# A change to a kernel

A Trainium2 kernel in Tile for eight cores. Each change is traced through the code before it is run; then its result is given, and at the end why.

## The inputs

From the reference program:

~~~python
D_MODEL = 1024
BATCH = 1
SEQ = 2048
DEPTH = 1
CHUNK = 64
N_MIXERS = 4
HEAD_DIM = 64
MIX_WIDTH = D_MODEL
MEM_LEN = 256
X_HEADS = 4
X_WIDTH = X_HEADS * HEAD_DIM
BRANCH_WIDTH = MIX_WIDTH + X_WIDTH
SG_BLOCK = 128
SG_GROUPS = 8
SG_GROUP_CH = MIX_WIDTH // SG_GROUPS
SWA_WINDOW = 128
SWA_Q_HEADS = MIX_WIDTH // HEAD_DIM
SWA_KV_HEADS = 2
SWA_GROUP = SWA_Q_HEADS // SWA_KV_HEADS
WINDOW_CHUNKS = SWA_WINDOW // CHUNK
BAND = (WINDOW_CHUNKS + 1) * CHUNK
REL_BUCKETS = 32
REL_MAX_DIST = 128
CONV_WIDTH = 31
SHORT_CONV_WIDTH = 3
D_FF = -(-8 * D_MODEL // (3 * 256)) * 256
DEEPNORM_ALPHA = (2 * DEPTH) ** 0.25
DEEPNORM_BETA = (8 * DEPTH) ** -0.25
LN_EPS = 1e-5
NEG_INF = -1e30
N_PER_TYPE = tuple(len(range(m, DEPTH, N_MIXERS)) for m in range(N_MIXERS))
kernel_name = 'hybrid_chunk_causal_interleaved_trunk'
_first_inputs = setup_float32
_narrow_inputs = setup_float32
~~~

The reference program's inputs, by name, type and shape, before any split over the cores:

~~~text
x: bfloat16 [1, 2048, 1024]
mem: bfloat16 [1, 256, 1024]
a_w_in: bfloat16 [1, 1024, 2304]
a_v_ln_g: bfloat16 [1, 1024]
a_v_ln_b: bfloat16 [1, 1024]
a_w_s: bfloat16 [1, 8, 128, 128]
a_b_s: bfloat16 [1, 8, 128]
b_w_in: bfloat16 [0, 1024, 1536]
b_sinks: bfloat16 [0, 16]
rel_bias: bfloat16 [32, 16]
c_w_in: bfloat16 [0, 1024, 2304]
c_conv_w: bfloat16 [0, 31, 1024]
c_conv_b: bfloat16 [0, 1024]
c_ln_g: bfloat16 [0, 1024]
c_ln_b: bfloat16 [0, 1024]
d_w_in: bfloat16 [0, 1024, 3328]
d_conv_w: bfloat16 [0, 3, 1024]
w_mem_kv: bfloat16 [1, 1024, 512]
w_o: bfloat16 [1, 1280, 1024]
ln1_g: bfloat16 [1, 1024]
ln1_b: bfloat16 [1, 1024]
ffn_w_in: bfloat16 [1, 1024, 5632]
ffn_w_down: bfloat16 [1, 2816, 1024]
ln2_g: bfloat16 [1, 1024]
ln2_b: bfloat16 [1, 1024]
~~~

## The kernel

This version passes the check below.

~~~python
import concourse.bass as bass
import concourse.tile as tile
from concourse import mybir
from concourse.libnrt import PhysicalAddress, logical_to_physical_core_id
from concourse.masks import make_identity
from concourse.replica_groups import get_dma_mask_from_physical
F32 = mybir.dt.float32
F32R = mybir.dt.float32r
BF16 = mybir.dt.bfloat16
AF = mybir.ActivationFunctionType
OP = mybir.AluOpType
AX = mybir.AxisListType
P = 128
ALPHA = 2.0 ** 0.25
EPS = 1e-5
GROUPS = [list(range(8))]
KT = 8
NF = 22
DFF = 2816
J0 = 6
NWARM = 5
PIECES = [(0, 64), (64, 64), (128, 64), (192, 32), (224, 32)]
def input_shard_spec():
    return {
        "x": (None, ("core_a", "core_b", "hbm"), None),
        "mem": (None, "core_a", None),
        "w_mem_kv": (None, None, ("core_b", "hbm")),
    }
def kernel(tc, ins, outs):
    nc = tc.nc
    out = outs[0]
    x, mem = ins["x"], ins["mem"]
    w_in = ins["a_w_in"][0].rearrange("(k p) n -> p k n", p=P)
    w_kv = ins["w_mem_kv"][0].rearrange("(p k) n -> p k n", p=P)
    w_o = ins["w_o"][0].rearrange("(k p) n -> p k n", p=P)
    w_f = ins["ffn_w_in"][0].rearrange("(k p) n -> p k n", p=P)
    w_d = ins["ffn_w_down"][0].rearrange("(k p) n -> p k n", p=P)
    with (
        tc.tile_pool(name="const", bufs=1) as cp,
        tc.tile_pool(name="act", bufs=1) as ap,
        tc.tile_pool(name="tmp", bufs=2) as tp,
        tc.tile_pool(name="wts", bufs=14) as wp,
        tc.tile_pool(name="mm", bufs=4, space=bass.MemoryType.PSUM) as pp,
        tc.tile_pool(name="acc", bufs=4, space=bass.MemoryType.PSUM) as pacc,
        tc.manual_schedule(),
    ):
        def wslot(name):
            return wp.tile([P, KT, 256], BF16, name=name, tag="w")
        def ps(shape, dt=F32, name="ps"):
            return pp.tile(shape, dt, name=name, tag="mm")
        def pa(shape, dt=F32, name="pa"):
            return pacc.tile(shape, dt, name=name, tag="acc")
        ident = cp.tile([P, P], BF16, name="ident")
        make_identity(nc, ident[:])
        ones = cp.tile([P, 512], BF16, name="ones")
        nc.vector.memset(ones[:], 1.0)
        mhalf = cp.tile([P, 1], F32, name="mhalf")
        nc.vector.memset(mhalf[:], -0.5)
        eps = cp.tile([P, 1], F32, name="eps")
        nc.vector.memset(eps[:], EPS)
        scr = cp.tile([P, 1], F32, name="scr")
        def preload(func):
            nc.scalar.activation(out=scr[:], in_=eps[:], func=func)
        preload(AF.Gelu_apprx_tanh)
        def load_in(c, parts=1):
            w = wslot(f"win{c}")
            n = KT // parts
            for i in range(parts):
                nc.sync.dma_start(out=w[:, i * n:(i + 1) * n, :], in_=w_in[:, i * n:(i + 1) * n, c * 256:(c + 1) * 256])
            return lambda k: w[:, k, :]
        x_sb = [ap.tile([P, 1024], BF16, name=f"x{t}") for t in range(2)]
        mem_sb = ap.tile([P, 1024], BF16, name="mem_sb")
        wkv_sb = ap.tile([P, KT, P], BF16, name="wkv_sb")
        ws_sb = ap.tile([P, 8, P], BF16, name="ws_sb")
        vgb = cp.tile([16, P], BF16, name="vgb")
        l1 = cp.tile([16, P], BF16, name="l1")
        bs_bc = cp.tile([P, 8, P], BF16, name="bs_bc")
        bc = {nm: cp.tile([P, 1024], BF16, name=nm + "_bc") for nm in ("ln1_g", "ln1_b")}
        bp = {(nm, w): cp.tile([P, w], BF16, name=f"{nm}_bp{w}") for nm in ("ln2_g", "ln2_b") for w in (512, 256)}
        def load_bc(nm):
            nc.sync.dma_start(out=bc[nm][:], in_=ins[nm][0:1, :].to_broadcast([P, 1024]))
        win = {}
        for t in range(2):
            nc.sync.dma_start(out=x_sb[t][:], in_=x[0, t * P:(t + 1) * P, :])
        win[4] = load_in(4, 2)
        win[5] = load_in(5, 2)
        nc.sync.dma_start(out=mem_sb[:], in_=mem[0])
        nc.sync.dma_start(out=vgb[0:8, :], in_=ins["a_v_ln_g"][0].rearrange("(g c) -> g c", c=P))
        nc.sync.dma_start(out=vgb[8:16, :], in_=ins["a_v_ln_b"][0].rearrange("(g c) -> g c", c=P))
        nc.sync.dma_start(out=wkv_sb[:], in_=w_kv)
        win[6] = load_in(6, 2)
        win[7] = load_in(7)
        nc.sync.dma_start(out=ws_sb[:], in_=ins["a_w_s"][0].rearrange("g (a r) j -> (g a) r j", r=8))
        warm = ps([P, 512], name="warm")
        for _ in range(NWARM):
            nc.tensor.matmul(warm[:], ones[:, 0:P], ones[:], start=True, stop=True)
        def transpose_rows(src, dst, cols):
            for h in range(2):
                tps = ps([P, 4, P], BF16, name="tps")
                for k in range(4):
                    nc.tensor.transpose(tps[:, k, :], src[:, 4 * h + k, :], ident[:])
                if h == 0:
                    nc.vector.tensor_copy(dst[h][:, :, cols], tps[:])
                else:
                    nc.scalar.copy(dst[h][:, :, cols], tps[:])
        def pair_tile(shape, name):
            return [ap.tile(shape, BF16, name=f"{name}{h}") for h in range(2)]
        def rstd_pool(mv):
            ve = tp.tile([P, 1], F32, name="ve", tag="ve")
            nc.gpsimd.tensor_scalar(out=ve[:], in0=mv[:, 1:2], scalar1=EPS, scalar2=None, op0=OP.add)
            rs = tp.tile([P, 1], F32, name="rs", tag="rs")
            nc.gpsimd.tensor_tensor(out=rs[:], in0=ve[:], in1=mhalf[:], op=OP.pow)
            return rs
        def aggr(st):
            mv = tp.tile([P, 2], F32, name="mv", tag="mv")
            nc.vector.bn_aggr(out=mv[:], in_=st[:].rearrange("p a b -> p (a b)"))
            return mv
        xT = pair_tile([P, 4, 256], "xT")
        z = [ap.tile([P, 1024], F32, name=f"z{t}", tag=f"ze{t}") for t in range(2)]
        def xTs(k, s):
            return xT[k // 4][:, k % 4, s]
        def rows(t):
            return slice(t * P, (t + 1) * P)
        def v_mm(pv, c, t, ks):
            for k in ks:
                nc.tensor.matmul(pv[:], xTs(k, rows(t)), win[4 + c](k), start=(k == 0), stop=(k == KT - 1))
        def v_gelu(pv, c, t):
            nc.scalar.activation(out=z[t][:, c * 256:(c + 1) * 256], in_=pv[:], func=AF.Gelu_apprx_tanh)
        def v_chunk(c, mid=None):
            pvs = [pa([P, 256], name="pv") for _ in range(2)]
            for ks in (range(0, 4), range(4, 8)) if c in (0, 2) else (range(8),):
                for t in range(2):
                    v_mm(pvs[t], c, t, ks)
                    if t == 0 and mid is not None:
                        mid()
            for t in range(2):
                v_gelu(pvs[t], c, t)
        for t in range(2):
            transpose_rows(x_sb[t][:].rearrange("p (k c) -> p k c", k=KT), xT, rows(t))
        v_chunk(0)
        memT = pair_tile([P, 4, P], "memT")
        v_chunk(1, lambda: transpose_rows(mem_sb[:].rearrange("p (c k) -> p k c", k=KT), memT, slice(0, P)))
        win[8] = load_in(8)
        win[0] = load_in(0)
        win[1] = load_in(1)
        nc.sync.dma_start(out=bs_bc[:], in_=ins["a_b_s"][:].rearrange("o g i -> o (g i)").to_broadcast([P, 1024]).rearrange("p (g i) -> p g i", g=8))
        for c in range(2, 4):
            win[c] = load_in(c)
        nc.sync.dma_start(out=l1[0:8, :], in_=ins["ln1_g"][0].rearrange("(g c) -> g c", c=P))
        nc.sync.dma_start(out=l1[8:16, :], in_=ins["ln1_b"][0].rearrange("(g c) -> g c", c=P))
        wo = []
        for c in range(5):
            w = wslot(f"wo{c}")
            v = w[:].rearrange("p a b -> p (a b)").rearrange("p (a b) -> p a b", a=2)
            nc.sync.dma_start(out=v, in_=w_o[:, 2 * c:2 * c + 2, :])
            wo.append(v)
        load_bc("ln1_g")
        load_bc("ln1_b")
        wf = {}
        for c in range(11):
            for half in range(2):
                w = wslot(f"wf{c}_{half}")
                nc.sync.dma_start(out=w[:], in_=w_f[:, :, half * DFF + c * 256: half * DFF + (c + 1) * 256])
                wf[c, half] = w
        wd = []
        for c in range(11):
            w = wslot(f"wd{c}")
            v = w[:].rearrange("p a b -> p (a b)").rearrange("p (a b) -> p a b", a=2)
            nc.sync.dma_start(out=v, in_=w_d[:, 2 * c:2 * c + 2, :])
            wd.append(v)
        for (nm, w), tile_ in bp.items():
            n = P * w // 1024
            for i in range(1024 // w):
                nc.sync.dma_start(out=tile_[n * i:n * i + n, :], in_=ins[nm][0:1, w * i:w * i + w].to_broadcast([n, w]))
        stv = [tp.tile([P, 2, 6], F32, name=f"stv{t}", tag=f"stv{t}") for t in range(2)]
        pkv = ps([P, P], name="pkv")
        for k in range(KT):
            nc.tensor.matmul(pkv[:], wkv_sb[:, k, :], memT[k // 4][:, k % 4, :], start=(k == 0), stop=(k == KT - 1))
        kvT = ap.tile([P, P], F32, name="kvT")
        nc.vector.tensor_copy(kvT[:], pkv[:])
        kvg = ap.tile([P, 8, P], F32, name="kvg")
        with tc.collective(replica_groups=GROUPS, shared_outs=[kvg[:]], sems=1) as cc:
            (recv,) = cc.sems
            inc = cc.remote_dma_broadcast_einops(kvg[:], kvT[:], remote_sem=recv, repeat="R p f -> S p R f")
            cc.wait_inc(recv, inc, acquire=[kvg[:]])
        for t in range(2):
            nc.vector.bn_stats(out=stv[t][:, 0, :], in_=z[t][:, 0:512])
        v_chunk(2)
        v_chunk(3)
        pcol = ps([P, 16], BF16, name="pcol")
        nc.tensor.transpose(pcol[:], vgb[:], ident[0:16, 0:16])
        vcol = cp.tile([P, 16], F32, name="vcol")
        nc.vector.tensor_copy(vcol[:], pcol[:])
        wT = ap.tile([P, 8, P], BF16, name="wT")
        wps = ps([P, 8, P], BF16, name="wps")
        for r in range(8):
            nc.tensor.transpose(wps[:, r, :], ws_sb[:, r, :], ident[:])
        nc.scalar.copy(wT[:].rearrange("j g (a r) -> j (g a) r", r=8), wps[:].rearrange("j r q -> j q r"))
        nc.gpsimd.memset(wT[64:128, :, 0:64], 0.0)
        zn = [ap.tile([P, 1024], BF16, name=f"zn{t}") for t in range(2)]
        mvs, rss = [], []
        for t in range(2):
            nc.vector.bn_stats(out=stv[t][:, 1, :], in_=z[t][:, 512:1024])
            mvs.append(aggr(stv[t]))
            rss.append(rstd_pool(mvs[t]))
        qT = ap.tile([P, 2, 256], F32R, name="qT")
        pq = ps([P, 2, 256], name="pq")
        T = ap.tile([P, 8, P], F32, name="T")
        for j in range(2):
            for k in range(KT):
                nc.tensor.matmul(pq[:, j, :], win[8](k)[:, j * P:(j + 1) * P], xTs(k, slice(0, 256)), start=(k == 0), stop=(k == KT - 1))
            pw = ps([P, 4, P], name="pw")
            nc.tensor.matmul(pw[:], ones[:, 0:P], wT[:, 4 * j:4 * j + 4, :], start=True, stop=True)
            for g in range(4 * j, 4 * j + 4):
                nc.scalar.activation(out=T[:, g, :], in_=pw[:, g % 4, :], func=AF.Identity, scale=vcol[:, 8 + g:9 + g])
        for t in range(2):
            nc.vector.tensor_scalar(out=zn[t][:], in0=z[t][:], scalar1=mvs[t][:, 0:1], scalar2=rss[t][:], op0=OP.subtract, op1=OP.mult)
        nc.vector.tensor_scalar(out=qT[:], in0=pq[:], scalar1=0.125, scalar2=None, op0=OP.mult)
        for hh in range(2):
            gs = slice(4 * hh, 4 * hh + 4)
            nc.gpsimd.tensor_tensor(out=T[:, gs, :], in0=T[:, gs, :], in1=bs_bc[:, gs, :], op=OP.add)
        uT = [ap.tile([P, 2, 256], BF16, name=f"uT{c}") for c in range(4)]
        br = [ap.tile([P, 2, 256], BF16, name=f"br{c}") for c in range(4)]
        bra = [ap.tile([P, 256], BF16, name=f"bra{j}") for j in range(2)]
        def u_mm(c, halves=(0, 1), pu=None):
            if pu is None:
                pu = pa([P, 2, 256], name="pu")
            for s in halves:
                for k in range(KT):
                    nc.tensor.matmul(pu[:, s, :], win[c](k)[:, s * P:(s + 1) * P], xTs(k, slice(0, 256)), start=(k == 0), stop=(k == KT - 1))
            return pu
        def u_gelu(c, pu):
            nc.scalar.activation(out=uT[c][:], in_=pu[:], func=AF.Gelu_apprx_tanh)
        def mix_mm(c):
            psv = ps([P, 2, 256], name="psv")
            for s in range(2):
                g = 2 * c + s
                for t in range(2):
                    nc.tensor.matmul(psv[:, s, rows(t)], zn[t][:, g * P:(g + 1) * P], wT[:, g, :], start=True, stop=True)
            return psv
        def mix_dve(c, psv):
            mt = tp.tile([P, 2, 256], F32, name="mt", tag="mt")
            for s in range(2):
                g = 2 * c + s
                nc.vector.scalar_tensor_tensor(out=mt[:, s, :].rearrange("p (a i) -> p a i", a=2), in0=psv[:, s, :].rearrange("p (a i) -> p a i", a=2), scalar=vcol[:, g:g + 1], in1=T[:, g:g + 1, :].to_broadcast([P, 2, P]), op0=OP.mult, op1=OP.add)
            nc.gpsimd.tensor_tensor(out=br[c][:], in0=mt[:], in1=uT[c][:], op=OP.mult)
        kT = ap.tile([P, 2, 2, P], F32R, name="kT")
        vT = ap.tile([P, 2, 2, P], BF16, name="vT")
        kvg_v = kvg[:].rearrange("p (a c) m -> p c a m", a=2)
        e = [ap.tile([P, 4, 256], F32, name=f"e{t}", tag=f"ze{t}") for t in range(2)]
        p = [[ap.tile([P, 2, 256], BF16, name=f"p{t}{par}", tag=f"pn{t}{par}") for par in range(2)] for t in range(2)]
        sm = [tp.tile([P, 4], F32, name=f"sm{t}", tag=f"sm{t}") for t in range(2)]
        nmx = [tp.tile([P, 4], F32, name=f"nmx{t}", tag=f"nmx{t}") for t in range(2)]
        def scores(t):
            pscs = [ps([P, 2, 256], name="psc") for _ in range(2)]
            for j in range(2):
                for par in range(2):
                    b0 = 64 * par
                    nc.tensor.matmul(pscs[par][:, j, :], qT[b0:b0 + 64, j, rows(t)], kT[b0:b0 + 64, j].rearrange("p a m -> p (a m)"), start=True, stop=True)
            return pscs
        def score_max(t, pscs):
            for par in range(2):
                nc.vector.reduce_max(out=nmx[t][:, 2 * par:2 * par + 2], in_=pscs[par][:], axis=AX.X, negate=True)
        def exps(t, pscs):
            for par in range(2):
                for j in range(2):
                    i = 2 * par + j
                    nc.scalar.activation(out=e[t][:, i, :], in_=pscs[par][:, j, :], func=AF.Exp, bias=nmx[t][:, i:i + 1], accum_out=sm[t][:, i:i + 1])
        def softmax_norm(t):
            ri = tp.tile([P, 4], F32, name="ri", tag="ri")
            nc.vector.reciprocal(out=ri[:], in_=sm[t][:])
            for i in range(4):
                nc.vector.tensor_scalar(out=p[t][i // 2][:, i % 2, :], in0=e[t][:, i, :], scalar1=ri[:, i:i + 1], scalar2=None, op0=OP.mult)
        pT = [ap.tile([P, 2, 2, 256], BF16, name=f"pT{par}") for par in range(2)]
        V = ap.tile([P, 2, 2, P], BF16, name="V")
        def p_transpose(t):
            for par in range(2):
                ptp = ps([P, 2, 2, P], BF16, name="ptp")
                for j in range(2):
                    for mc in range(2):
                        nc.tensor.transpose(ptp[:, j, mc, :], p[t][par][:, j, mc * P:(mc + 1) * P], ident[:])
                if par == 0:
                    nc.vector.tensor_copy(pT[par][:, :, :, rows(t)], ptp[:])
                else:
                    nc.scalar.copy(pT[par][:, :, :, rows(t)], ptp[:])
        def attn_out(j):
            pat = ps([P, 256], name="pat")
            for mc in range(2):
                for par in range(2):
                    nc.tensor.matmul(pat[64 * par:64 * par + 64, :], V[:, mc, j, 64 * par:64 * par + 64], pT[par][:, j, mc, :], start=(mc == 0), stop=(mc == 1))
            if j == 0:
                nc.vector.tensor_copy(bra[j][:], pat[:])
            else:
                nc.scalar.copy(bra[j][:], pat[:])
        pus = {}
        pus[0] = u_mm(0)
        u_gelu(0, pus[0])
        for c in range(2):
            psv = mix_mm(c)
            if c == 0:
                mix_dve(0, psv)
        pus[1] = u_mm(1)
        u_gelu(1, pus[1])
        preload(AF.Exp)
        mix_dve(1, psv)
        nc.vector.tensor_copy(kT[:], kvg_v[:, 0:2])
        scs = [scores(t) for t in range(2)]
        for t in range(2):
            score_max(t, scs[t])
            exps(t, scs[t])
        pus[2] = u_mm(2)
        nc.vector.tensor_copy(vT[:], kvg_v[:, 2:4])
        softmax_norm(0)
        u_gelu(2, pus[2])
        pus[3] = u_mm(3)
        u_gelu(3, pus[3])
        preload(AF.Silu)
        pvt = ps([P, 2, 2, P], BF16, name="pvt")
        for j in range(2):
            for a in range(2):
                nc.tensor.transpose(pvt[:, a, j, :], vT[:, j, a, :], ident[:])
        nc.vector.tensor_copy(V[:], pvt[:])
        mix_dve(2, mix_mm(2))
        softmax_norm(1)
        mix_dve(3, mix_mm(3))
        ya = [[None, None], [None, None]]
        KORD = list(range(10))
        def wo_mm(t, hh, ks):
            if ya[t][hh] is None:
                ya[t][hh] = pa([P, 512], name=f"ya{t}{hh}")
            for kt in ks:
                l = br[kt // 2][:, kt % 2, rows(t)] if kt < 8 else bra[kt - 8][:, rows(t)]
                nc.tensor.matmul(ya[t][hh][:], l, wo[kt // 2][:, kt % 2, hh * 512:(hh + 1) * 512], start=(kt == KORD[0]), stop=(kt == KORD[-1]))
        wo_mm(0, 0, KORD[:4])
        p_transpose(0)
        p_transpose(1)
        wo_mm(0, 1, KORD[:4])
        attn_out(0)
        attn_out(1)
        pcol2 = ps([P, 16], BF16, name="pcol2")
        nc.tensor.transpose(pcol2[:], l1[:], ident[0:16, 0:16])
        l1col = cp.tile([P, 16], F32, name="l1col")
        nc.vector.tensor_copy(l1col[:], pcol2[:])
        x1T = pair_tile([P, 4, 256], "x1T")
        n1 = [[ap.tile([P, 512], BF16, name=f"n1_{t}{hh}", tag=f"pn{t}{hh}") for hh in range(2)] for t in range(2)]
        r2 = [ap.tile([P, 1024], F32, name=f"r2_{t}", tag=f"ze{t}") for t in range(2)]
        def ytile(hh):
            return tp.tile([P, 512], F32, name="y", tag=f"y{hh}")
        st1 = [tp.tile([P, 2, 6], F32, name=f"st1_{t}", tag=f"st1_{t}") for t in range(2)]
        y1 = [[ytile(hh) for hh in range(2)] for t in range(2)]
        ln1mv = [None, None]
        def halves(hh):
            return slice(hh * 512, (hh + 1) * 512)
        def ln1_half(t, hh):
            nc.vector.scalar_tensor_tensor(out=y1[t][hh][:], in0=x_sb[t][:, halves(hh)], scalar=ALPHA, in1=ya[t][hh][:], op0=OP.mult, op1=OP.add)
            nc.vector.bn_stats(out=st1[t][:, hh, :], in_=y1[t][hh][:])
            if hh == 1:
                mv = aggr(st1[t])
                ln1mv[t] = (mv, rstd_pool(mv))
        def ln1_apply(t):
            mv, rs = ln1mv[t]
            for hh in range(2):
                nc.vector.tensor_scalar(out=n1[t][hh][:], in0=y1[t][hh][:], scalar1=mv[:, 0:1], scalar2=rs[:], op0=OP.subtract, op1=OP.mult)
        def x1_transpose(t, hhs=(0, 1)):
            for hh in hhs:
                tps = ps([P, 4, P], BF16, name="tps1")
                for k in range(4):
                    nc.tensor.transpose(tps[:, k, :], n1[t][hh][:, k * P:(k + 1) * P], ident[:])
                for k in range(4):
                    o_ = x1T[hh][:, k, rows(t)]
                    kk = 4 * hh + k
                    if hh == 0:
                        nc.vector.tensor_scalar(out=o_, in0=tps[:, k, :], scalar1=l1col[:, kk:kk + 1], scalar2=l1col[:, 8 + kk:9 + kk], op0=OP.mult, op1=OP.add)
                    else:
                        nc.scalar.activation(out=o_, in_=tps[:, k, :], func=AF.Identity, scale=l1col[:, kk:kk + 1], bias=l1col[:, 8 + kk:9 + kk])
        def residual(t):
            for hh in range(2):
                nc.gpsimd.tensor_tensor(out=r2[t][:, halves(hh)], in0=n1[t][hh][:], in1=bc["ln1_g"][:, halves(hh)], op=OP.mult)
            nc.gpsimd.tensor_tensor(out=r2[t][:], in0=r2[t][:], in1=bc["ln1_b"][:], op=OP.add)
        hT = ap.tile([P, NF, 256], BF16, name="hT")
        FK = [0, 4, 1, 5, 2, 6, 3, 7]
        def ffn_in(f, c0, n):
            c, s = f // 2, f % 2
            pf = ps([P, 2, n], name="pf")
            for half in range(2):
                for k in FK:
                    nc.tensor.matmul(pf[:, half, :], wf[c, half][:, k, s * P:(s + 1) * P], x1T[k // 4][:, k % 4, c0:c0 + n], start=(k == FK[0]), stop=(k == FK[-1]))
            sl = tp.tile([P, n], F32, name="sl", tag="sl")
            nc.scalar.activation(out=sl[:], in_=pf[:, 0, :], func=AF.Silu)
            nc.vector.tensor_tensor(out=hT[:, f, c0:c0 + n], in0=sl[:], in1=pf[:, 1, :], op=OP.mult)
        wo_mm(0, 0, KORD[4:])
        ln1_half(0, 0)
        wo_mm(0, 1, KORD[4:])
        ln1_half(0, 1)
        wo_mm(1, 0, KORD)
        wo_mm(1, 1, KORD[:4])
        ln1_apply(0)
        x1_transpose(0, (0,))
        ln1_half(1, 0)
        wo_mm(1, 1, KORD[4:6])
        x1_transpose(0, (1,))
        wo_mm(1, 1, KORD[6:])
        ln1_half(1, 1)
        ffn_in(0, 0, P)
        ffn_in(1, 0, P)
        ln1_apply(1)
        ffn_in(2, 0, P)
        ffn_in(3, 0, P)
        x1_transpose(1)
        for f in range(4, J0):
            ffn_in(f, 0, P)
        residual(0)
        residual(1)
        def width(j):
            return 1024 * PIECES[j][1] // P
        r2p = [ap.tile([P, width(j)], F32, name=f"r2p{j}") for j in range(len(PIECES))]
        def move_residual(j):
            r0, n = PIECES[j]
            w = width(j)
            for i in range(P // n):
                nc.scalar.dma_start(out=r2p[j][n * i:n * i + n, :], in_=r2[r0 // P][r0 % P:r0 % P + n, w * i:w * i + w])
        for f in range(J0):
            ffn_in(f, P, P)
        for f in range(J0, NF):
            ffn_in(f, 0, 256)
            if 10 <= f < 10 + len(PIECES):
                move_residual(f - 10)
        preload(AF.Sqrt)
        ev = [ap.tile([P, 8, width(j)], BF16, name=f"ev{j}") for j in range(len(PIECES))]
        def out_view(j, i):
            r0, n = PIECES[j]
            w = width(j)
            return out[0].rearrange("(r q) d -> q r d", r=8)[r0:r0 + n, :, w * i:w * i + w]
        def rstd_act(mv):
            sd = tp.tile([P, 1], F32, name="sd", tag="sd")
            nc.scalar.activation(out=sd[:], in_=mv[:, 1:2], func=AF.Sqrt, bias=eps[:])
            rs = tp.tile([P, 1], F32, name="rs2", tag="rs2")
            nc.vector.reciprocal(out=rs[:], in_=sd[:])
            return rs
        def down_piece(j):
            r0, n = PIECES[j]
            w = width(j)
            nt = P // n
            yd = pa([P, w], name="yd")
            for f in range(NF):
                for i in range(nt):
                    nc.tensor.matmul(yd[n * i:n * i + n, :], hT[:, f, r0:r0 + n], wd[f // 2][:, f % 2, w * i:w * i + w], start=(f == 0), stop=(f == NF - 1))
            y = tp.tile([P, w], F32, name="yp", tag="yp")
            nc.vector.scalar_tensor_tensor(out=y[:], in0=r2p[j][:], scalar=ALPHA, in1=yd[:], op0=OP.mult, op1=OP.add)
            sx = tp.tile([P, nt, 6], F32, name="sx", tag=f"sx{nt}")
            nc.vector.bn_stats(out=sx[:, 0, :], in_=y[:])
            for i in range(2):
                nc.vector.tensor_copy(sx[64 * i:64 * i + 64, 1, :], sx[64 - 64 * i:P - 64 * i, 0, :])
            if nt == 4:
                for i in range(4):
                    o_ = 32 * (i ^ 1)
                    nc.vector.tensor_copy(sx[32 * i:32 * i + 32, 2:4, :], sx[o_:o_ + 32, 0:2, :])
            mv = aggr(sx)
            nc.vector.scalar_tensor_tensor(out=y[:], in0=y[:], scalar=mv[:, 0:1], in1=bp["ln2_g", w][:], op0=OP.subtract, op1=OP.mult)
            rs = rstd_act(mv)
            nc.vector.scalar_tensor_tensor(out=ev[j][:, 0, :], in0=y[:], scalar=rs[:], in1=bp["ln2_b", w][:], op0=OP.mult, op1=OP.add)
        with tc.collective(replica_groups=GROUPS, shared_outs=[b[:] for b in ev], sems=len(PIECES)) as cc:
            for j in range(len(PIECES)):
                down_piece(j)
            for arm in tc.SwitchCoreId([mybir.EngineType.Pool, mybir.EngineType.SP], n=256):
                r = arm.logical % 8
                base = arm.logical - r
                dst = PhysicalAddress.from_phys(logical_to_physical_core_id(base, arm.node_id_4), node_id=arm.node_id_4)
                if r == 0:
                    n = 0
                    for q in range(1, 8):
                        src = logical_to_physical_core_id(base + q, arm.node_id_4)
                        n += get_dma_mask_from_physical(src, dst.phys).bit_count()
                    cc.wait_entry_barrier(synchronizes=[])
                    for j, (r0, nr) in enumerate(PIECES):
                        cc.wait_inc(cc.sems[j], n, acquire=[ev[j][:]])
                        for i in range(P // nr):
                            nc.sync.dma_start(out=out_view(j, i), in_=ev[j][nr * i:nr * i + nr])
                else:
                    for j in range(len(PIECES)):
                        cc.remote_dma(ev[j][:, r, :], ev[j][:, 0, :], remote_sem=cc.sems[j], pid=dst.pnc, routing_id=dst.rid,
                                      dma_engine_mask=get_dma_mask_from_physical(arm.pa.phys, dst.phys))
~~~

## The check

Each version is built for the chip and then run in the instruction-level simulator with its race detector on. The run must end, and the outputs must be finite and agree with the reference within bounds. A version can fail by a data race, a semaphore race, a deadlock, NaN or inf, wrong values, a read of memory that it has not written, or a refusal by the build. The simulator fills memory that was never written with NaN and refuses most reads of bytes that still belong to an earlier tile. Tile gives a tile its slot at its first write; tiles of one tag take their slots in the order in which the code first writes them, while other ready work may be reordered; a deadlock over slots is found when the kernel is built. The race detector takes semaphore waits and drains, with what follows from them, as order. Queue order serves between TensorE's matmuls and transposes, except in the row-tile case below; on another engine it does not order a compute instruction's write after an earlier compute instruction's read, whatever the distance. It also counts as data races, when nothing orders them, two engines on one PSUM bank and 32-partition quadrant, reads included; two matmuls from different row tiles of one tiling mode into one bank and quadrant; and two Pool instructions in which different Q7 cores both read or both write the same 16 partitions, the cores being counted from each operand's start partition. A wait on an engine's compute instruction covers its earlier compute instructions. Most reads of SBUF or PSUM bytes last written under another tensor's name are refused, padding included.

## Change 1, to the kernel above

~~~diff
--- before.py
+++ after.py
@@ -58,6 +58,8 @@
         nc.vector.memset(mhalf[:], -0.5)
         eps = cp.tile([P, 1], F32, name="eps")
         nc.vector.memset(eps[:], EPS)
+        ident_a = cp.tile([P, P], F32R, name="ident_a")
+        nc.vector.tensor_scalar(out=ident_a[:], in0=ident[:], scalar1=ALPHA, scalar2=None, op0=OP.mult)
         scr = cp.tile([P, 1], F32, name="scr")
         def preload(func):
             nc.scalar.activation(out=scr[:], in_=eps[:], func=func)
@@ -209,6 +211,7 @@
         for j in range(2):
             for k in range(KT):
                 nc.tensor.matmul(pq[:, j, :], win[8](k)[:, j * P:(j + 1) * P], xTs(k, slice(0, 256)), start=(k == 0), stop=(k == KT - 1))
+        for j in range(2):
             pw = ps([P, 4, P], name="pw")
             nc.tensor.matmul(pw[:], ones[:, 0:P], wT[:, 4 * j:4 * j + 4, :], start=True, stop=True)
             for g in range(4 * j, 4 * j + 4):
@@ -271,23 +274,25 @@
             nc.vector.reciprocal(out=ri[:], in_=sm[t][:])
             for i in range(4):
                 nc.vector.tensor_scalar(out=p[t][i // 2][:, i % 2, :], in0=e[t][:, i, :], scalar1=ri[:, i:i + 1], scalar2=None, op0=OP.mult)
-        pT = [ap.tile([P, 2, 2, 256], BF16, name=f"pT{par}") for par in range(2)]
+        pT = [ap.tile([P, 2, 2, 2, P], BF16, name=f"pT{t}") for t in range(2)]
         V = ap.tile([P, 2, 2, P], BF16, name="V")
         def p_transpose(t):
+            ptp = ps([P, 2, 2, 2, P], BF16, name="ptp")
             for par in range(2):
-                ptp = ps([P, 2, 2, P], BF16, name="ptp")
                 for j in range(2):
                     for mc in range(2):
-                        nc.tensor.transpose(ptp[:, j, mc, :], p[t][par][:, j, mc * P:(mc + 1) * P], ident[:])
-                if par == 0:
-                    nc.vector.tensor_copy(pT[par][:, :, :, rows(t)], ptp[:])
-                else:
-                    nc.scalar.copy(pT[par][:, :, :, rows(t)], ptp[:])
+                        nc.tensor.transpose(ptp[:, par, j, mc, :], p[t][par][:, j, mc * P:(mc + 1) * P], ident[:])
+            o_ = pT[t][:]
+            if t == 0:
+                nc.scalar.copy(o_, ptp[:])
+            else:
+                nc.vector.tensor_copy(o_, ptp[:])
         def attn_out(j):
             pat = ps([P, 256], name="pat")
-            for mc in range(2):
-                for par in range(2):
-                    nc.tensor.matmul(pat[64 * par:64 * par + 64, :], V[:, mc, j, 64 * par:64 * par + 64], pT[par][:, j, mc, :], start=(mc == 0), stop=(mc == 1))
+            for t in range(2):
+                for mc in range(2):
+                    for par in range(2):
+                        nc.tensor.matmul(pat[64 * par:64 * par + 64, rows(t)], V[:, mc, j, 64 * par:64 * par + 64], pT[t][:, par, j, mc, :], start=(mc == 0), stop=(mc == 1))
             if j == 0:
                 nc.vector.tensor_copy(bra[j][:], pat[:])
             else:
@@ -295,6 +300,7 @@
         pus = {}
         pus[0] = u_mm(0)
         u_gelu(0, pus[0])
+        nc.scalar.copy(kT[:], kvg_v[:, 0:2])
         for c in range(2):
             psv = mix_mm(c)
             if c == 0:
@@ -303,28 +309,27 @@
         u_gelu(1, pus[1])
         preload(AF.Exp)
         mix_dve(1, psv)
-        nc.vector.tensor_copy(kT[:], kvg_v[:, 0:2])
         scs = [scores(t) for t in range(2)]
         for t in range(2):
             score_max(t, scs[t])
             exps(t, scs[t])
         pus[2] = u_mm(2)
-        nc.vector.tensor_copy(vT[:], kvg_v[:, 2:4])
+        nc.gpsimd.tensor_copy(vT[:], kvg_v[:, 2:4])
         softmax_norm(0)
         u_gelu(2, pus[2])
         pus[3] = u_mm(3)
         u_gelu(3, pus[3])
-        preload(AF.Silu)
         pvt = ps([P, 2, 2, P], BF16, name="pvt")
         for j in range(2):
             for a in range(2):
                 nc.tensor.transpose(pvt[:, a, j, :], vT[:, j, a, :], ident[:])
         nc.vector.tensor_copy(V[:], pvt[:])
-        mix_dve(2, mix_mm(2))
         softmax_norm(1)
-        mix_dve(3, mix_mm(3))
+        psv2 = mix_mm(2)
+        psv3 = mix_mm(3)
+        mix_dve(2, psv2)
         ya = [[None, None], [None, None]]
-        KORD = list(range(10))
+        KORD = [0, 1, 2, 3, 8, 9, 4, 5, 6, 7]
         def wo_mm(t, hh, ks):
             if ya[t][hh] is None:
                 ya[t][hh] = pa([P, 512], name=f"ya{t}{hh}")
@@ -334,6 +339,8 @@
         wo_mm(0, 0, KORD[:4])
         p_transpose(0)
         p_transpose(1)
+        mix_dve(3, psv3)
+        preload(AF.Silu)
         wo_mm(0, 1, KORD[:4])
         attn_out(0)
         attn_out(1)
@@ -343,7 +350,7 @@
         nc.vector.tensor_copy(l1col[:], pcol2[:])
         x1T = pair_tile([P, 4, 256], "x1T")
         n1 = [[ap.tile([P, 512], BF16, name=f"n1_{t}{hh}", tag=f"pn{t}{hh}") for hh in range(2)] for t in range(2)]
-        r2 = [ap.tile([P, 1024], F32, name=f"r2_{t}", tag=f"ze{t}") for t in range(2)]
+        r2 = [ap.tile([P, 1024], F32 if t == 0 else F32R, name=f"r2_{t}", tag=f"ze{t}") for t in range(2)]
         def ytile(hh):
             return tp.tile([P, 512], F32, name="y", tag=f"y{hh}")
         st1 = [tp.tile([P, 2, 6], F32, name=f"st1_{t}", tag=f"st1_{t}") for t in range(2)]
@@ -413,7 +420,7 @@
         residual(1)
         def width(j):
             return 1024 * PIECES[j][1] // P
-        r2p = [ap.tile([P, width(j)], F32, name=f"r2p{j}") for j in range(len(PIECES))]
+        r2p = [ap.tile([P, width(j)], F32, name=f"r2p{j}") for j in range(2)]
         def move_residual(j):
             r0, n = PIECES[j]
             w = width(j)
@@ -423,7 +430,7 @@
             ffn_in(f, P, P)
         for f in range(J0, NF):
             ffn_in(f, 0, 256)
-            if 10 <= f < 10 + len(PIECES):
+            if 10 <= f < 12:
                 move_residual(f - 10)
         preload(AF.Sqrt)
         ev = [ap.tile([P, 8, width(j)], BF16, name=f"ev{j}") for j in range(len(PIECES))]
@@ -442,13 +449,18 @@
             w = width(j)
             nt = P // n
             yd = pa([P, w], name="yd")
+            if j > 1:
+                for i in range(nt):
+                    nc.tensor.matmul(yd[n * i:n * i + n, :], ident_a[:, r0 - P:r0 - P + n], r2[1][:, w * i:w * i + w], start=True, stop=False)
             for f in range(NF):
                 for i in range(nt):
-                    nc.tensor.matmul(yd[n * i:n * i + n, :], hT[:, f, r0:r0 + n], wd[f // 2][:, f % 2, w * i:w * i + w], start=(f == 0), stop=(f == NF - 1))
+                    nc.tensor.matmul(yd[n * i:n * i + n, :], hT[:, f, r0:r0 + n], wd[f // 2][:, f % 2, w * i:w * i + w], start=(f == 0 and j < 2), stop=(f == NF - 1))
             y = tp.tile([P, w], F32, name="yp", tag="yp")
-            nc.vector.scalar_tensor_tensor(out=y[:], in0=r2p[j][:], scalar=ALPHA, in1=yd[:], op0=OP.mult, op1=OP.add)
+            if j < 2:
+                nc.vector.scalar_tensor_tensor(out=y[:], in0=r2p[j][:], scalar=ALPHA, in1=yd[:], op0=OP.mult, op1=OP.add)
+            src = y if j < 2 else yd
             sx = tp.tile([P, nt, 6], F32, name="sx", tag=f"sx{nt}")
-            nc.vector.bn_stats(out=sx[:, 0, :], in_=y[:])
+            nc.vector.bn_stats(out=sx[:, 0, :], in_=src[:])
             for i in range(2):
                 nc.vector.tensor_copy(sx[64 * i:64 * i + 64, 1, :], sx[64 - 64 * i:P - 64 * i, 0, :])
             if nt == 4:
@@ -456,7 +468,7 @@
                     o_ = 32 * (i ^ 1)
                     nc.vector.tensor_copy(sx[32 * i:32 * i + 32, 2:4, :], sx[o_:o_ + 32, 0:2, :])
             mv = aggr(sx)
-            nc.vector.scalar_tensor_tensor(out=y[:], in0=y[:], scalar=mv[:, 0:1], in1=bp["ln2_g", w][:], op0=OP.subtract, op1=OP.mult)
+            nc.vector.scalar_tensor_tensor(out=y[:], in0=src[:], scalar=mv[:, 0:1], in1=bp["ln2_g", w][:], op0=OP.subtract, op1=OP.mult)
             rs = rstd_act(mv)
             nc.vector.scalar_tensor_tensor(out=ev[j][:, 0, :], in0=y[:], scalar=rs[:], in1=bp["ln2_b", w][:], op0=OP.mult, op1=OP.add)
         with tc.collective(replica_groups=GROUPS, shared_outs=[b[:] for b in ev], sems=len(PIECES)) as cc:
~~~

### Trace

1. The hunks in order.
- `ident_a`: new [128,128] F32R constant in `const`, written by VectorE from `ident` times ALPHA.
- `pw` and `T` move to a second `j` loop, after both halves of `pq` (tag "mm").
- `pT`: indexed by `t`, [P,2,2,2,P]. `ptp` is one tile per `t`. `attn_out` gains a `t` loop.
- `kT` copy: now on ScalarE after `u_gelu(0)`. `vT` copy: now on Pool.
- `mix_mm(2)` and `mix_mm(3)` run together. `mix_dve(3, psv3)` and `preload(AF.Silu)` go after the transposes. `KORD` is reordered.
- `r2[1]` becomes F32R. `r2p` and `move_residual` shrink to pieces 0 and 1.
- `down_piece`, j > 1: an `ident_a` × `r2[1]` matmul opens the `yd` group. VectorE then reads `yd` directly.

2. `ident_a`. Who writes `ident` first? `make_identity(nc, ident[:])` does, earlier in the code. VectorE writes all 128 columns of F32R, the dtype that `qT` already receives from the same kind of instruction. The tile costs 512 B, while three `r2p` tiles of 2048 + 1024 + 1024 B go. Space closes.

3. Loop split. Order of first writes in "mm" was pq, pw0, pw1 and still is. `T[:, g, :]` is written for g = 0..3 then 4..7, before the Pool adds. `pq` is read by `qT` later. Closed.

4. `ptp`: 2·2·2·128 bf16 = 2048 B, exactly one bank. Each transpose writes 128 elements, an even run on a 4-byte boundary, so the pairing of 2-byte slots is harmless. ScalarE reads the t = 0 bank whole and VectorE the t = 1 bank whole; they are two tiles, so two banks.

5. `attn_out(0)`. At t=0, mc=0, par=0 the output is `pat[0:64, 0:128]` with start; par=1 is `pat[64:128, 0:128]`, other quadrants. mc=1 adds to both. At t=1, mc=0 the start goes to columns 128:256 and clears the bits of the bank on those quadrants. Does that lose the t=0 sum? The Trainium skill (PSUM) says only bits are cleared, not data, and the t=0 group is complete by then. The last trip, t=1, mc=1, par=1, adds on bits set by its own start. `pT[t][:, par, j, mc, :]` matches the layout written. All have K = 128, so there is one row tile. Closed.

6. Slots of "mm" around the move: pvt, psv2, psv3, ptp(0) fill four. ptp(1) needs one back: `nc.vector.tensor_copy(V[:], pvt[:])` stands earlier on VectorE and waits only on transposes already issued. pat(0) can take the slot of psv2 (`mix_dve(2, psv2)` is earlier) and pat(1) that of psv3 (`mix_dve(3, psv3)` stands before `attn_out`). pcol2 follows ptp(0), read by ScalarE. No cycle.

7. `kT` on ScalarE: `kvg_v[:, 0:2]` is [P,2,2,P], like `kT`, and is written before `scores`. Could ScalarE block a peer while waiting for `kvg`? The broadcast reads `kvT`, copied by VectorE earlier and independent of later ScalarE work. No cycle. `vT` on Pool: SBUF in and SBUF out, both from partition 0, so every Q7 core keeps its own 16 partitions. Its reader is a TensorE transpose, ordered by a semaphore.

8. `KORD = [0,1,2,3,8,9,4,5,6,7]`. `[:4]` opens with kt = 0, start true. `[4:]` begins with 8 and 9, reading `bra[0]` and `bra[1]`, written by `attn_out` before. The last is kt = 7, stop. For `ya[1][1]`: [:4], [4:6] = 8,9, [6:] = 4..7; each kt occurs once. `br[3]` comes from `mix_dve(3)`, issued before these. Weight slots `wo[4]` and `wo[2]` are both done by the end of `wo_mm(1, 1, ...)`. Closed. `preload(AF.Silu)` only writes `scr`.

9. Residual ranges. `if 10 <= f < 12` calls move_residual(0) and (1), filling `r2p[0]`, `r2p[1]`; only j < 2 reads them. `r2[1]` stays live under its own name until piece 4; nothing follows it in tag ze1. Its last write is the Pool add with F32R output.

10. Arithmetic of the new matmul. j=2: r0=128, n=64, w=512, nt=2; `ident_a[:, 0:64]`, outputs at partitions 0 and 64, rows 0..63 of `r2[1]`. j=3: r0=192, n=32, w=256, nt=4; `ident_a[:, 64:96]`, outputs at 0, 32, 64, 96. j=4: `ident_a[:, 96:128]`. The product is ALPHA·r2 of the right rows and columns. Each start clears only the quadrants that it writes; then f=0 has start `(f == 0 and j < 2)` = False and adds. Values are right if the instruction is accepted.

11. Is that instruction legal? Both operands are F32R, K = 128, N = 512 or 256, one bank: fine so far. The output of j=2, i=1 is `yd[64:128, :]` with 64 stationary columns, which is column tile 64. The earlier F32R matmuls in `scores` split only rows (`qT[b0:b0 + 64, ...]`) and write all 128 partitions from 0. The other column-tiled matmuls (`pat`, `yd` with `hT`) are bf16. So a column tile at an offset is new for F32R.
The Trainium skill (PSUM) says that float32r matmuls force col_grp=0xf, all four column groups. The Trainium skill (TensorE) says that a column tile is carried by that mask, that the output's start partition is the column tile, and that the compiler back end enforces this. A 64-column tile at 64 needs the two upper groups alone; a 32-column tile at 32 needs one. A mask forced to all four describes a tile at column 0. For `yd[64:128, :]` the two requirements contradict each other. The skill does not print a refusal for exactly this pair, so this follows by inference.

12. The VectorE tail for j > 1. `bn_stats` reads `yd` [P,512] or [P,256] after the group's last matmul. The `scalar_tensor_tensor` has `yd` as its only PSUM tensor, with `bp` and the pointer `mv` in SBUF, all starting at partition 0. `y` is first written there in full, before `ev`. "acc" has four banks; yd(4) reuses the bank of yd(0), whose last reader is the `y` write of piece 0. TensorE writes it only after that release. No collision and no stale read.

13. Weighing. Indices, slots, banks and orders all close, and no race or wrong value appears. What remains is the F32R matmul at output partitions 32, 64 and 96. A conflict there would be met at build, before anything runs. It is likely rather than certain, since the link between the forced mask and a refusal is inferred. The forecast is a refusal by the build at the `ident_a` matmul of `down_piece(2)`, i = 1. If it is accepted, the version should pass.

Verdict before the run: the build refuses it (chance of passing: 42 in 100).

### Result

The version passed the check.

## Why change 1 passed

A near version was refused by the build:

~~~text
ValueError: only gpsimd can initiate dmas that cast (dtypes that differ, or float32r to float32r), but attempted to cast in_=AP(tensor=Tile(name='r2_1_721', shape=VecI64([128, 1024]), dtype=dt.float32r, base_partition=0, manual_sbuf_range=None, manual_base_name=None, donated_from=None), offset=0, ap=[[1024, 64], [1, 512]], const_val=None, runtime_checks=(), dep_tracking_offset=None) to out=AP(tensor=Tile(name='r2p2_951', shape=VecI64([128, 512]), dtype=dt.float32r, base_partition=0, manual_sbuf_range=None, manual_base_name=None, donated_from=None), offset=0, ap=[[512, 64], [1, 512]], const_val=None, runtime_checks=(), dep_tracking_offset=None)
~~~

From that version to this one:

~~~diff
--- before.py
+++ after.py
@@ -421,5 +421,5 @@
         def width(j):
             return 1024 * PIECES[j][1] // P
-        r2p = [ap.tile([P, width(j)], F32 if j < 2 else F32R, name=f"r2p{j}") for j in range(3)]
+        r2p = [ap.tile([P, width(j)], F32, name=f"r2p{j}") for j in range(2)]
         def move_residual(j):
             r0, n = PIECES[j]
@@ -431,5 +431,5 @@
         for f in range(J0, NF):
             ffn_in(f, 0, 256)
-            if 10 <= f < 13:
+            if 10 <= f < 12:
                 move_residual(f - 10)
         preload(AF.Sqrt)
@@ -450,14 +450,14 @@
             nt = P // n
             yd = pa([P, w], name="yd")
-            if j > 2:
+            if j > 1:
                 for i in range(nt):
                     nc.tensor.matmul(yd[n * i:n * i + n, :], ident_a[:, r0 - P:r0 - P + n], r2[1][:, w * i:w * i + w], start=True, stop=False)
             for f in range(NF):
                 for i in range(nt):
-                    nc.tensor.matmul(yd[n * i:n * i + n, :], hT[:, f, r0:r0 + n], wd[f // 2][:, f % 2, w * i:w * i + w], start=(f == 0 and j <= 2), stop=(f == NF - 1))
+                    nc.tensor.matmul(yd[n * i:n * i + n, :], hT[:, f, r0:r0 + n], wd[f // 2][:, f % 2, w * i:w * i + w], start=(f == 0 and j < 2), stop=(f == NF - 1))
             y = tp.tile([P, w], F32, name="yp", tag="yp")
-            if j <= 2:
+            if j < 2:
                 nc.vector.scalar_tensor_tensor(out=y[:], in0=r2p[j][:], scalar=ALPHA, in1=yd[:], op0=OP.mult, op1=OP.add)
-            src = y if j <= 2 else yd
+            src = y if j < 2 else yd
             sx = tp.tile([P, nt, 6], F32, name="sx", tag=f"sx{nt}")
             nc.vector.bn_stats(out=sx[:, 0, :], in_=src[:])
~~~

The riskiest point is the new dtype of `r2[1]`, declared `F32 if t == 0 else F32R`, because `r2` also feeds the DMA `nc.scalar.dma_start(out=r2p[j]...`. The message states the rule: only gpsimd may start a DMA that casts, and float32r to float32r counts as a cast. The Trainium skill (DMA) agrees that a float32r destination always casts and that casting needs the GpSimd queue.

The near version ran `move_residual` for f = 10, 11 and 12. Piece 2 is (128, 64), so `r0 // P` = 1 picks `r2[1]`, and the ACT queue was asked to fill the F32R tile `r2p2`. That is the pair in the message.

In the passing version, `if 10 <= f < 12:` moves only pieces 0 and 1. Rows 0 to 127 come from `r2[0]`, F32 into F32, with no cast. Pieces 2 to 4 use no DMA for their residual: TensorE reads `r2[1]` in place through `ident_a`. `if j > 1:` opens their group and `start=(f == 0 and j < 2)` keeps the later start from clearing it. `src = y if j < 2 else yd` follows the same split.

The build and simulator also took F32R matmuls whose output starts at partition 32, 64 or 96. Their behaviour on a chip is not run.

The trace in hindsight. Step 11 went wrong. From the remark that float32r matmuls force col_grp=0xf it inferred that an output at `yd[64:128, :]` contradicts its column tile and would likely be refused. The PSUM page makes that remark about which quadrants `first_mm` clears, and reports that silicon followed the written quadrants instead. It states no refusal. The TensorE page's rule that the output's start partition is the column tile is met by `yd[n * i:n * i + n, :]` with n = 64 or 32, all multiples of 32. The step itself admitted that no such rule is printed, yet the forecast rested on it.

Step 9 reached the right ranges but did not ask which DMA could meet the F32R tile. Comparing `r2[r0 // P]` for r0 = 0 and 64 with the dtype list would have closed the one build rule that the near version breaks. Steps 5, 6, 8, 10 and 12 hold on recount.

To carry over. When a change makes a tile F32R for a matmul, list every DMA that reads or writes that tile and check its issuing queue, since a float32r destination counts as a cast and needs gpsimd. A remark on how a mask field is set is not by itself a refusal rule.
